# Two-layer gated trunk with indexed top-k attention and Winograd-style output product

A Trainium2 kernel in raw Bass, and a series of changes to it. Each change is traced through the code, then its result is given.

For each of two layers the kernel normalises 512 tokens, transposes them on the tensor engine and multiplies them by weight groups, with every operand split into a rounded high part (scalar) and a remainder (vector) so that three matmul passes replace one. An index branch builds scores in `score`, `topk_round` turns them into a 0 or `FILL` mask, and four attention heads produce `yb_hi` and `yb_lo`. The gated results are summed in `g_b`, and the output projection runs as seven block products over 14 jobs, each added to or subtracted from `x_sb` out of a PSUM bank. Sync streams weight units through four raw slots, and Pool stashes and reloads `x_sb`, loads parameters and issues the accumulating weight loads. Every order across engines is a semaphore count, such as `s_job` per job, `s_wlo` per weight unit and `s_res` per output addition.

## The inputs

The reference program's inputs, by name, type and shape:

~~~text
x: float32 [1, 512, 1024]
norm_g: float32 [2, 1024]
w_in: float32 [2, 1024, 6216]
gate_b: float32 [2, 2, 1024]
a_ln_g: float32 [2, 512]
a_ln_b: float32 [2, 512]
a_ws: float32 [2, 4, 128, 128]
a_bs: float32 [2, 4, 128]
q_norm_g: float32 [2, 128]
k_norm_g: float32 [2, 128]
w_oa: float32 [2, 512, 1024]
w_ob: float32 [2, 512, 1024]
w_out: float32 [2, 1024, 1024]
~~~

## The kernel

This version passes the check below. Parts that the changes do not touch are left out, as marked.

~~~python
from contextlib import ExitStack
import concourse.bass as bass
import numpy as np
from concourse import mybir
from concourse.alu_op_type import AluOpType as ALU
F32 = mybir.dt.float32
F32R = mybir.dt.float32r
ACT = mybir.ActivationFunctionType
AX = mybir.AxisListType
P = 128
DEPTH, SEQ, D = 2, 512, 1024
CHUNK = 64
EPS = 1e-6
ROPE_THETA = 10000.0
A_WIDTH, A_GROUPS = 512, 4
HEADS, DH = 4, 128
IH, ID = 8, 64
TOPK = min(256, SEQ // 4)
SPLITS = dict(u=A_WIDTH, va=A_WIDTH, za=A_WIDTH, q=HEADS * DH, k=HEADS * DH, vb=HEADS * DH, zb=HEADS * DH,
              iq=IH * ID, ik=ID, iw=IH, ga=D, gb=D)
COL = dict(zip(SPLITS, np.cumsum([0] + list(SPLITS.values())[:-1]).tolist()))
IN_WIDTH = sum(SPLITS.values())
TILES = SEQ // P
ORDER = [1, 0, 3, 2]
assert TOPK >= P
KD = D // P
W512 = 512
SMALL = ID + IH
INDEX = IH * ID + SMALL
ROT_I = (IH + 1) * ID
ATT_SCALE = DH ** -0.5
IDX_SCALE = ID ** -0.5 * IH ** -0.5
FILL = -(2.0 ** 126)
TAKEN = -(2.0 ** 127)
SILU_HALF = 0.5
GROUPS = [
# ... lines 37 to 45 left out
N_PARAMS = 5
TOKEN_MAJOR = {"iq", "k", "q", "vb", "va", "out"}
FIRST_JOB = np.cumsum([0] + [g[3] for g in GROUPS]).tolist()
NJOBS = FIRST_JOB[-1]
NQ = 4
RAW = 4
WARM_UP = 18
GBANKS = 3
PRODUCTS = ["a11", "a12", "s5", "s6", "s3", "s4", "a22"]
W_BLOCK = {"a11": (0, 0), "a12": (1, 0), "s5": (0, 1), "s6": (1, 1), "s3": (1, 1), "s4": (0, 1), "a22": (1, 0)}
W_ADDS = {"s5", "s3", "s4", "a22"}
W_HOME = {"a11": (0, 0), "a12": (0, 1), "s5": (1, 0), "s6": (1, 1), "s3": (0, 0), "s4": (1, 0), "a22": (1, 1)}
SUM_BANK = {"a11": (2, 1), "a12": (7, 3), "s5": (5, 6), "s6": (5, 6), "s3": (2, 1), "s4": (2, 1), "a22": (2, 1)}
OPENS = {"a11", "a12", "s5"}
GOES_TO = {"a11": (0, 0, 1), "a12": (0, 0, 1), "s5": (1, 1, -1), "s6": (0, 1, -1), "s3": (0, 1, -1), "s4": (1, 1, -1),
           "a22": (1, 0, 1)}
HALF_K = KD // 2
OUT_G = len(GROUPS) - 1
OUT_U = OUT_G * NQ
UNITS = OUT_U + 2 * len(PRODUCTS)
LATE_UNITS = dict(scalar=[-1, 0, 1, 1, 4, 5, 6, 7, 9, 9], vector=[-1, 1, 2, 3, 5, 6, 7, 8, 9, 10])
def jobs_of(name):
    return [FIRST_JOB[g] + j for g in range(len(GROUPS)) if GROUPS[g][0] == name for j in range(GROUPS[g][3])]
JOB_IQ, JOB_K, JOB_Q, JOB_VB, JOB_VA, JOB_U, JOB_ZB, JOB_ZA, JOB_GA, JOB_OA, JOB_GB, JOB_OB, JOB_OUT = (
    jobs_of(n) for n in ("iq", "k", "q", "vb", "va", "u", "zb", "za", "ga", "oa", "gb", "ob", "out"))
PLAIN = JOB_OUT[0]
BANK_USES = [sum(n % GBANKS == b for n in range(PLAIN)) + (b > 0) for b in range(GBANKS)]
def job_of(name, pos):
    return PLAIN + 2 * PRODUCTS.index(name) + pos
def tiles_of_job(n):
    i, pos = divmod(n - PLAIN, 2)
    name = PRODUCTS[i]
    low, half, sign = GOES_TO[name]
    return name, pos, 2 * low + 1 - pos, half, sign
TILE_DONE = {t: max(n - PLAIN + 1 for n in JOB_OUT if tiles_of_job(n)[2] == t) for t in range(TILES)}
assert [TILE_DONE[t] for t in ORDER] == [9, 10, 13, 14]
AFTER_QI = {JOB_IQ[t] + 2: t for t in range(TILES)}
AFTER_K = {JOB_K[t] + 2: t for t in range(TILES)}
AFTER_Q = {JOB_Q[t] + 2: t for t in range(TILES)}
IDX_STEPS = [(b, h) for b in range(1, TILES) for h in range(IH)]
AFTER_IDX = {6 + n // 2: [n - n % 2, n - n % 2 + 1] for n in range(len(IDX_STEPS))}
AFTER_WS = JOB_VA[2]
LN_TILES = {JOB_ZB[0]: [0, 1], JOB_ZB[1]: [2, 3]}
AFTER_MIX = {JOB_ZB[3]: [0, 1], JOB_ZA[0]: [2, 3]}
ATT_STEPS = [(h, b) for b in range(TILES) for h in range(HEADS)]
_slots = list(range(JOB_ZA[2], JOB_GA[-1] + 1)) + JOB_OA[1::2] + JOB_GB
AFTER_ATT = {_slots[i]: i for i in range(len(ATT_STEPS) + 2)}
SPLIT_YB = {JOB_GB[4]: [0, 1], JOB_GB[5]: [2], JOB_GB[6]: [3]}
assert min(SPLIT_YB) > max(AFTER_ATT)
X_AFTER = {2: [1], 4: [2], 5: [3]}
ROUNDS = TOPK // 8
TOPK_SLOTS = {10: [(1, 1)], 11: [(1, 1)], 12: [(1, 2)], 13: [(1, 2)], 14: [(1, 2)], 15: [(1, 3)], 16: [(1, 3)],
              17: [(1, 2)], 18: [(2, 3)], 19: [(2, 3)], 20: [(2, 3)], 21: [(2, 3)], 22: [(2, 3)],
              23: [(2, 1), (3, 2)], 28: [(3, 2)], 29: [(3, 1)], **{s: [(3, 1)] for s in range(32, 43)}}
class Signal:
    def __init__(self, ctx, nc, name, per_layer, seeded=True):
        self.sem, self.per = ctx.enter_context(nc.semaphore(name)), per_layer
        self.seeded = seeded
    def at(self, layer, n):
        return layer * self.per + (self.per if self.seeded else 0) + n
class Steps:
    def __init__(self, ctx, nc, name):
        self.sem, self.n, self.waited = ctx.enter_context(nc.semaphore(name)), 0, 0
    def link(self, engine, instruction):
        self.mark(instruction)
        self.join(engine)
    def mark(self, instruction):
        self.n += 1
        instruction.then_inc(self.sem, 1)
    def join(self, engine):
        if self.n > self.waited:
            engine.wait_ge(self.sem, self.n)
            self.waited = self.n
    def end_layer(self, engine):
        self.join(engine)
        engine.sem_clear(self.sem)
        self.n = self.waited = 0
def trunk(nc, x, norm_g, w_in, gate_b, a_ln_g, a_ln_b, a_ws, a_bs, q_norm_g, k_norm_g, w_oa, w_ob, w_out,
          ident, rope_cs, out):
    ctx = ExitStack()
    with ctx:
        def sb(name, shape, dt=F32, keep=ctx):
            return keep.enter_context(nc.sbuf_tensor(name, shape, dt))
# ... lines 129 to 155 left out
        with ExitStack() as early:
            q_t = sb("q_t", [P, HEADS, SEQ], keep=early)
            with ExitStack() as inner:
                k_t = sb("k_t", [P, HEADS, SEQ], keep=inner)
            with ExitStack() as inner:
                xn = sb("xn", [P, 2, D], keep=inner)
        yb_lo = sb("yb_lo", [P, HEADS, SEQ], F32R)
        yb_hi = sb("yb_hi", [P, HEADS, SEQ], F32R)
        with ExitStack() as early:
            lng_bc = sb("lng_bc", [P, A_WIDTH], keep=early)
            lnb_bc = sb("lnb_bc", [P, A_WIDTH], keep=early)
            bs_bc = sb("bs_bc", [P, A_GROUPS, P], keep=early)
            ws_raw = sb("ws_raw", [P, A_GROUPS, P], keep=early)
# ... lines 169 to 179 left out
        t_half = sb("t_half", [P, 2, SEQ])
        silu_um = sb("silu_um", [P, (2 * (ROT_I + IH) + 2 * ROT_I) - 2 * SEQ])
        silu_z, um = silu_um[:, 0:SEQ], silu_um[:, SEQ:2 * SEQ]
        rot = sb("rot", [P, ROT_I + ID])
        probs = sb("probs", [P, 2, SEQ])
        probs_t = sb("probs_t", [P, SEQ])
        with ExitStack() as early:
            norm_bc = sb("norm_bc", [P, D], keep=early)
        score = sb("score", [P, sum(P * (b + 1) for b in range(1, TILES))])
        eye = sb("eye", [P, P])
        rope = sb("rope", [P, TILES, DH + ID])
        cq, sq, ci, si = (rope[:, :, a:b] for a, b in
                          ((0, DH // 2), (DH // 2, DH), (DH, DH + ID // 2), (DH + ID // 2, DH + ID)))
        diag = sb("diag", [P, P])
# ... lines 194 to 209 left out
        bank = [ctx.enter_context(nc.psum_tensor(f"bank{i}", [P, W512], F32)) for i in range(8)]
        def sig(name, per, seeded=True):
            return Signal(ctx, nc, name, per, seeded)
        s_x0 = [ctx.enter_context(nc.semaphore(f"x_in{t}")) for t in range(TILES)]
        s_small_in = sig("small_weights_in", 16, False)
        s_norm0 = ctx.enter_context(nc.semaphore("first_norm_in"))
        s_norm = ctx.enter_context(nc.semaphore("second_norm_in"))
# ... lines 217 to 219 left out
        s_wraw = [ctx.enter_context(nc.semaphore(f"weights_raw{i}")) for i in range(RAW)]
        s_wadd = [ctx.enter_context(nc.semaphore(f"weights_added{i}")) for i in range(RAW)]
# ... lines 222 to 225 left out
        s_init = ctx.enter_context(nc.semaphore("tiles_initialised"))
        s_zero = ctx.enter_context(nc.semaphore("zero_tile_written"))
# ... lines 228 to 286 left out
        s_s4 = sig("s4_made", 1)
        s_shi3 = sig("s6_s3_s4_hi_written", 3)
        s_slo3 = sig("s6_s3_s4_lo_written", 3)
        s_out = ctx.enter_context(nc.semaphore("out_stored"))
        s_stash = sig("x_stashed_tiles_01", 16, False)
        s_stash2 = sig("x_stashed_tiles_23", 16, False)
        s_eye = ctx.enter_context(nc.semaphore("identity_in"))
        vec = Steps(ctx, nc, "vector_steps")
        act_ = Steps(ctx, nc, "scalar_steps")
        poo = Steps(ctx, nc, "gpsimd_steps")
        def seed(engine, *signals):
            for s in signals:
                engine.sem_inc(s.sem, s.per)
        block = ctx.enter_context(nc.Block())
        def block_cols(b):
            at = sum(P * (c + 1) for c in range(1, b))
            return slice(at, at + P * (b + 1))
        def weights(g):
            if g == 0:
                return index_hi[:, :, 0:W512], index_lo[:, :, 0:W512]
            return (w_hi1[:], w_lo1[:]) if g % 2 else (w_hi0[:], w_lo0[:])
        def slot_free(layer, g):
            if g >= 2:
                return s_job.at(layer, FIRST_JOB[g - 1])
            return s_job.at(layer, (job_of("s3", 1) + 1 if g == 0 else NJOBS) - NJOBS)
        def raw_slot(layer, u):
            return (layer * UNITS + u) % RAW
        def landed(layer, u):
            slot = raw_slot(layer, u)
            before = [(k, v) for k in range(layer + 1) for v in range(UNITS if k < layer else u + 1)
                      if raw_slot(k, v) == slot and unit_adds(v) == unit_adds(u)]
            return (s_wadd if unit_adds(u) else s_wraw)[slot], 16 * len(before)
        def unit_adds(u):
            return u >= OUT_U and PRODUCTS[(u - OUT_U) // 2] in W_ADDS
        def out_weights(layer, u):
            name, part = PRODUCTS[(u - OUT_U) // 2], (u - OUT_U) % 2
            low, half = W_BLOCK[name]
            row = low * HALF_K * P + 2 * part * P
            return w_out[layer:layer + 1, row:row + 2 * P, half * W512:(half + 1) * W512] \
                .rearrange("a (k p) n -> p (a k) n", p=P)
        def out_home(name):
            region, upper = W_HOME[name]
            k = slice(HALF_K * upper, HALF_K * upper + HALF_K)
            return ((w_hi1, w_lo1) if region else (w_hi0, w_lo0)), k
# ... lines 331 to 340 left out
        def small_view(tile, s):
            return tile[:, 2 * s:2 * s + 2].rearrange("p a (b q) -> p (a b) q", b=2)
        def top(tile, k=slice(0, HALF_K)):
            return tile[:, k, 0:SEQ // 2]
        def bottom(tile, k=slice(0, HALF_K)):
            return tile[:, k, SEQ // 2:SEQ]
        def left_operand(name):
            upper = slice(HALF_K, KD)
            return {"a11": (top(h_hi), top(h_lo)), "a12": (top(h_hi, upper), top(h_lo, upper)),
                    "a22": (bottom(h_hi, upper), bottom(h_lo, upper)), "s5": (bottom(h_hi), bottom(h_lo)),
                    "s6": (small_view(yb_hi, 0), small_view(yb_lo, 0)),
                    "s3": (small_view(yb_hi, 1), small_view(yb_lo, 1)),
                    "s4": (s4_hl[:, 0], s4_hl[:, 1])}[name]
        s5_s4_raw = t_half[:].rearrange("p a (b q) -> p (a b) q", b=2)
        s3_raw = silu_um[:, 0:2 * SEQ].rearrange("p (k q) -> p k q", k=HALF_K)
        SUMS = ["s6", "s3", "s4"]
        def raw_sum(name):
            return {"s6": top(g_b, slice(HALF_K, KD)), "s3": s3_raw, "s4": s5_s4_raw}[name]
        def quarters_in(j, engine):
            g = next(i for i in range(len(GROUPS)) if FIRST_JOB[i] <= j < FIRST_JOB[i + 1])
            if g == OUT_G:
                return [OUT_U + 4 + i for i, job in enumerate(LATE_UNITS[engine]) if job == j - PLAIN]
            slots = [0, 1, 2, 2] if GROUPS[g][3] == NQ else dict(scalar=[0, 1, 2, 3], vector=[1, 2, 4, 5])[engine]
            return [NQ * (g + 1) + qt for qt in range(NQ) if slots[qt] == j - FIRST_JOB[g]]
        @block.sync
        def _(sp):
            def x_in(i):
                t = ORDER[i]
                sp.dma_start(x_sb[:, t, :], x[t * P:(t + 1) * P, :]).then_inc(s_x0[i], 16)
            x_in(0)
            for layer in range(DEPTH):
                for u in range(UNITS):
                    g, qt = divmod(u, NQ)
                    if layer == 0:
                        for i in X_AFTER.get(u, []):
                            x_in(i)
                    if unit_adds(u):
                        continue
                    if layer > 0 or u >= RAW:
                        sp.wait_ge(s_wlo.sem, s_wlo.at(layer, u - RAW + 1))
                    slot = raw_slot(layer, u)
                    if u >= OUT_U:
                        part = out_weights(layer, u)
                    else:
                        name, matrix, col, _ = GROUPS[g]
                        src = dict(w_in=w_in, w_oa=w_oa, w_ob=w_ob)[matrix][layer:layer + 1]
                        if matrix in ("w_oa", "w_ob"):
                            part = src[:, qt * P:(qt + 1) * P, :].rearrange("a p (c n) -> (a p) c n", c=2)
                        else:
                            part = src[:, 2 * qt * P:(2 * qt + 2) * P, col:col + W512] \
                                .rearrange("a (k p) n -> p (a k) n", p=P)
                    sp.dma_start(w_raw[:, slot], part).then_inc(s_wraw[slot], 16)
            for name in ("a12", "s3", "s4", "a22"):
                for pos in range(2):
                    n = job_of(name, pos)
                    _, _, t, half, _ = tiles_of_job(n)
                    cols = slice(half * W512, (half + 1) * W512)
                    sp.wait_ge(s_res.sem, s_res.at(DEPTH - 1, n - PLAIN + 1))
                    sp.dma_start(out[t * P:(t + 1) * P, cols], x_sb[:, t, cols]).then_inc(s_out, 16)
            sp.wait_ge(s_out, 16 * 2 * TILES)
        @block.gpsimd
        def _(pool):
            seed(pool, s_xg, s_cos)
            def small_weights(layer):
                pool.dma_start(s_raw[:], w_in[layer:layer + 1, :, COL["ik"]:COL["ik"] + SMALL]
                               .rearrange("a (k p) n -> p (a k) n", p=P)).then_inc(s_small_in.sem, 16)
            for layer in range(DEPTH):
                l = slice(layer, layer + 1)
                if layer == 0:
                    small_weights(0)
                pool.wait_ge(s_xn.sem, s_xn.at(layer, 1))
                pool.dma_start(rope[:], rope_cs).then_inc(s_rope.sem, 16)
                for dst, src in ((kg_bc, k_norm_g), (qg_bc, q_norm_g)):
                    pool.dma_start(dst[:], src[l].to_broadcast([P, dst.shape[1]])).then_inc(s_kq.sem, 16)
                parameters = [
                    (lng_bc, a_ln_g[l].to_broadcast([P, A_WIDTH])),
# ... lines 417 to 419 left out
                    (gate_raw, gate_b[l].rearrange("a p c -> (a p) c"))]
                pool.wait_ge(s_xn.sem, s_xn.at(layer, 2))
                pool.wait_ge(s_res.sem, s_res.at(layer, 0))
                for t in range(TILES):
                    pool.wait_ge(s_x0[t], 16)
                stash = out.rearrange("(t p) d -> p t d", p=P)
                pool.dma_start(stash[:, 0:2], x_sb[:, 0:2]).then_inc(s_stash.sem, 16)
                pool.wait_ge(s_kq.sem, s_kq.at(layer, 32))
                pool.wait_ge(s_rope.sem, s_rope.at(layer, 16))
# ... lines 429 to 434 left out
                for n in range(TILES):
                    pool.wait_ge(s_stage.sem, s_stage.at(layer, n + 1))
                    b = ORDER[n]
                    first = 0 if b else IH
                    times_cos(n, stage[:, n % 2, first * ID:ROT_I], IH + 1 - first, ID, ci[:, b])
                for n in range(2 * TILES):
                    g_bc = kg_bc if n < TILES else qg_bc
                    tile = stage[:, (TILES + n) % 2, 0:HEADS * DH].rearrange("p (h d) -> p h d", h=HEADS)
                    pool.wait_ge(s_rinv.sem, s_rinv.at(layer, n + 1))
                    poo.link(pool, nc.gpsimd.tensor_tensor(
                        tile, tile, rstd[:, HEADS * n:HEADS * n + HEADS].unsqueeze(2).to_broadcast([P, HEADS, DH]),
                        ALU.mult))
                    nc.gpsimd.tensor_tensor(tile, tile, g_bc[:].unsqueeze(1).to_broadcast([P, HEADS, DH]),
                                            ALU.mult).then_inc(s_xg.sem, 1)
                    pool.wait_ge(s_xg.sem, s_xg.at(layer, n + 1))
                    times_cos(TILES + n, stage[:, (TILES + n) % 2, 0:HEADS * DH], HEADS, DH, cq[:, n % TILES])
                    if n == 0:
                        pool.dma_start(stash[:, 2:4], x_sb[:, 2:4]).then_inc(s_stash2.sem, 16)
                    if n < N_PARAMS:
                        dst, src = parameters[n]
                        pool.dma_start(dst[:], src).then_inc(s_par.sem, 16)
                pool.wait_ge(s_yblo.sem, s_yblo.at(layer, HEADS))
                pool.wait_ge(s_stash.sem, s_stash.at(layer, 16))
                pool.wait_ge(s_stash2.sem, s_stash2.at(layer, 16))
                pool.dma_start(x_sb[:], out.rearrange("(t p) d -> p t d", p=P)).then_inc(s_xback.sem, 16)
                if layer + 1 < DEPTH:
                    pool.dma_start(norm_bc[:], norm_g[layer + 1]).then_inc(s_norm, 16)
                for u in range(OUT_U, UNITS):
                    if u == OUT_U + 8 and layer + 1 < DEPTH:
                        pool.wait_ge(s_sum.sem, s_sum.at(layer, KD))
                        small_weights(layer + 1)
                    if unit_adds(u):
                        slot = raw_slot(layer, u)
                        pool.wait_ge(s_wlo.sem, s_wlo.at(layer, u - RAW + 1))
                        pool.dma_start(w_raw[:, slot], out_weights(layer, u), accum_op=ALU.add) \
                            .then_inc(s_wadd[slot], 16)
                poo.end_layer(pool)
        @block.tensor
        def _(pe):
            seed(pe, s_job, s_xt, s_rott, s_idxp, s_wst, s_mix, s_qk, s_pt, s_pv)
            def transpose_x(layer, t):
                pe.wait_ge(s_xn.sem, s_xn.at(layer, t + 1))
                if t >= 2:
                    pe.wait_ge(s_hlo.sem, s_hlo.at(layer, 2 * (t - 1)))
                for half in range(2):
                    dst = bank[3 + 2 * (t % 2) + half]
                    for k in range(4):
                        kk = 4 * half + k
                        last = nc.tensor.transpose(dst[:, k * P:(k + 1) * P], xn[:, t % 2, kk * P:(kk + 1) * P], eye[:])
                    last.then_inc(s_xt.sem, 1)
            def transpose_rotated(layer, n):
                pe.wait_ge(s_rot.sem, s_rot.at(layer, n + 1))
# ... lines 487 to 495 left out
                if index:
                    last = nc.tensor.transpose(bank[6][:, 0:P], rot[:, IH * ID:IH * ID + 2 * ID], eye[:])
                last.then_inc(s_rott.sem, 1)
            def index_logits(layer, n):
                b, h = IDX_STEPS[n]
# ... lines 501 to 507 left out
            def transpose_ws(layer):
                pe.wait_ge(s_par.sem, s_par.at(layer, 16 * N_PARAMS))
                pe.wait_ge(s_rotc.sem, s_rotc.at(layer, 3 * TILES))
                for g in range(A_GROUPS):
                    last = nc.tensor.transpose(bank[5][:, g * P:(g + 1) * P], ws_raw[:, g], eye[:])
                last.then_inc(s_wst.sem, 1)
# ... lines 514 to 523 left out
            def attend(layer, i):
# ... lines 525 to 542 left out
                if i < len(ATT_STEPS):
# ... lines 544 to 548 left out
                    nc.tensor.matmul(bank[3 + i % 2][:, 0:P * (b + 1)], q_t[:, h, b * P:(b + 1) * P],
                                     k_t[:, h, 0:P * (b + 1)], start=True, stop=True).then_inc(s_qk.sem, 1)
            def three_pass(dst, pairs, ready=None):
                for n, (s_h, s_l, m_h, m_l) in enumerate(pairs):
# ... lines 553 to 558 left out
            def out_job(layer, n):
# ... lines 560 to 566 left out
                    pe.wait_ge(s_yb.sem, s_yb.at(layer, TILES))
                elif name != "s5":
                    before = dict(s6="s5", s3="a11", s4="s3", a22="s4")[name]
                    pe.wait_ge(s_res.sem, s_res.at(layer, job_of(before, pos) - PLAIN + 1))
                (w_hi, w_lo), w_k = out_home(name)
                a_hi, a_lo = left_operand(name)
                for k in range(HALF_K):
                    if pos == 0 and k % 2 == 0:
                        pe.wait_ge(s_wlo.sem, s_wlo.at(layer, OUT_U + 2 * PRODUCTS.index(name) + k // 2 + 1))
                    if name == "a11":
                        pe.wait_ge(s_mlo.sem, s_mlo.at(layer, k // 2 + 1))
                    elif name == "a12":
                        pe.wait_ge(s_mlo.sem, s_mlo.at(layer, (HALF_K + k) // 2 + 1))
                    elif name == "s5":
                        pe.wait_ge(s_s5lo.sem, s_s5lo.at(layer, k // 2 + 1))
                    elif name == "a22":
                        pe.wait_ge(s_blo.sem, s_blo.at(layer, 1))
                    elif name in SUMS and k == 0:
                        pe.wait_ge(s_slo3.sem, s_slo3.at(layer, SUMS.index(name) + 1))
                    wk, first = w_k.start + k, k == 0 and name in OPENS
                    nc.tensor.matmul(dst[:], a_hi[:, k, tok], w_lo[:, wk], start=first, stop=False, skip_group_check=True)
                    nc.tensor.matmul(dst[:], a_lo[:, k, tok], w_hi[:, wk], start=False, stop=False, skip_group_check=True)
                    last = nc.tensor.matmul(dst[:], a_hi[:, k, tok], w_hi[:, wk], start=False, stop=(k == HALF_K - 1),
                                            skip_group_check=True)
                last.then_inc(s_job.sem, 1)
            def job(layer, g, j):
                name = GROUPS[g][0]
# ... lines 594 to 605 left out
                    def ready(k):
                        if j == 0:
                            pe.wait_ge(s_wlo.sem, s_wlo.at(layer, NQ * g + k + 1))
                            pe.wait_ge(done.sem, done.at(layer, k + 1))
# ... lines 610 to 617 left out
                    def ready(k):
                        if j == 0 and k % 2 == 0:
                            pe.wait_ge(s_wlo.sem, s_wlo.at(layer, NQ * g + k // 2 + 1))
                last = three_pass(dst[:], pairs, ready)
                last.then_inc(s_job.sem, 1)
            def index_job(layer, t):
                tok, half = slice(ORDER[t] * P, (ORDER[t] + 1) * P), INDEX // 2
                pe.wait_ge(s_free[t % GBANKS].sem, s_free[t % GBANKS].at(layer, t // GBANKS))
                def products(dst, first, k, width=half):
                    for n, (h, w) in enumerate(((h_hi, index_lo), (h_lo, index_hi), (h_hi, index_hi))):
                        last = nc.tensor.matmul(dst[:, 0:width], h[:, k, tok], w[:, k, first:first + width],
                                                start=(k == 0 and n == 0), stop=(k == KD - 1 and n == 2))
                    return last
                if ORDER[t] == 0:
                    for k in range(KD):
                        if k % (KD // 2) == 0:
                            pe.wait_ge(s_hlo.sem, s_hlo.at(layer, 2 * t + k // (KD // 2) + 1))
                        if k == KD // 2 and t + 1 < TILES:
                            transpose_x(layer, t + 1)
                        last = products(bank[t % GBANKS], IH * ID, k, SMALL)
                    last.then_inc(s_job.sem, 1)
                    return
                for ks in ((range(KD // 2), range(KD // 2, KD)) if t == 0 else (range(KD),)):
                    for k in ks:
                        if k % (KD // 2) == 0:
                            pe.wait_ge(s_hlo.sem, s_hlo.at(layer, 2 * t + k // (KD // 2) + 1))
                        if k == KD // 2 and t + 1 < TILES:
                            transpose_x(layer, t + 1)
                        if t == 0 and k % 2 == 0:
# ... lines 647 to 651 left out
                    for k in ks:
                        if t == 2 and k == KD // 2:
                            transpose_rotated(layer, 0)
                        last = products(bank[7], half, k)
                last.then_inc(s_job.sem, 1)
            pe.wait_ge(s_zero, 1)
            for _ in range(WARM_UP):
                nc.tensor.matmul(bank[6][:, 0:P], probs_t[:, 0:P], probs_t[:, 0:P], start=True, stop=True)
            pe.wait_ge(s_eye, 16)
            transpose_x(0, 0)
            for layer in range(DEPTH):
# ... lines 663 to 688 left out
        def _(act):
# ... lines 690 to 694 left out
            def rounded(layer, u):
                (hi, _), free = home(layer, u)
                sem, value = landed(layer, u)
                act.wait_ge(sem, value)
                act.wait_ge(s_job.sem, free)
                nc.scalar.activation(hi, w_raw[:, raw_slot(layer, u)], ACT.Copy).then_inc(s_whi.sem, 1)
            def merged_hi(layer, pair):
                act.wait_ge(s_sum.sem, s_sum.at(layer, 2 * pair + 2))
                k = slice(2 * pair, 2 * pair + 2)
                nc.scalar.activation(top(h_hi, k), top(g_b, k), ACT.Copy, scale=0.5).then_inc(s_mhi.sem, 1)
            def bottom_hi(layer):
                k = slice(HALF_K, KD)
                act.wait_ge(s_sum.sem, s_sum.at(layer, KD))
                nc.scalar.activation(bottom(h_hi, k), bottom(g_b, k), ACT.Copy, scale=0.5).then_inc(s_bhi.sem, 1)
            def s5_rounded(layer, pair):
                act.wait_ge(s_s5.sem, s_s5.at(layer, pair + 1))
                k = slice(2 * pair, 2 * pair + 2)
                nc.scalar.activation(bottom(h_hi, k), s5_s4_raw[:, k], ACT.Copy, scale=0.5).then_inc(s_s5hi.sem, 1)
# ... lines 713 to 720 left out
            def root(layer, dst, src, scale=1.0):
                return nc.scalar.activation(dst, src, ACT.Sqrt, bias=eps[:], scale=scale)
# ... lines 723 to 814 left out
            def beside(layer, n):
# ... lines 816 to 853 left out
                if n in JOB_OB:
                    d = n - JOB_OB[0]
                    if d == 0:
                        act.wait_ge(s_job.sem, s_job.at(layer, JOB_GB[-1] + 1))
                    if d == KD - 1:
                        s5_rounded(layer, 0)
# ... lines 860 to 870 left out
                if n == JOB_OUT[8]:
                    bottom_hi(layer)
            def x_std(layer, t):
                c = 2 * TILES * HEADS + t
                act.wait_ge(s_res.sem, s_res.at(layer, TILE_DONE[ORDER[t]] - len(JOB_OUT)))
                act.wait_ge(s_x0[t], 16)
                if t == 0:
                    act.wait_ge(s_max.sem, s_max.at(layer, 0))
                act_.link(act, nc.scalar.activation(probs[:].rearrange("p a q -> p (a q)"), x_sb[:, ORDER[t]], ACT.Square, scale=D ** -0.5,
                                                    accum_out=ms[:, c:c + 1]))
                root(layer, std[:, c:c + 1], ms[:, c:c + 1]).then_inc(s_xstd.sem, 1)
            def h_rounded(layer, t):
                used = job_of("s3", 1) if ORDER[t] < TILES // 2 else JOB_OUT[-1]
                act.wait_ge(s_job.sem, s_job.at(layer, used + 1 - NJOBS))
                for half in range(2):
                    act.wait_ge(s_xt.sem, s_xt.at(layer, 2 * t + half + 1))
                    nc.scalar.activation(h_hi[:, 4 * half:4 * half + 4, ORDER[t] * P:(ORDER[t] + 1) * P],
                                         bank[3 + 2 * (t % 2) + half][:].rearrange("p (c q) -> p c q", c=4),
                                         ACT.Copy).then_inc(s_hhi.sem, 1)
            def small_rounded(layer):
                act.wait_ge(s_small_in.sem, s_small_in.at(layer, 16))
                act.wait_ge(s_job.sem, slot_free(layer, 0))
                nc.scalar.activation(index_hi[:, :, W512:INDEX], s_raw[:], ACT.Copy).then_inc(s_shi.sem, 1)
            act.wait_ge(s_init, 1)
            x_std(0, 0)
            for layer in range(DEPTH):
                if layer == 0:
                    rounded(layer, 0)
                    h_rounded(layer, 0)
                    rounded(layer, 1)
                    x_std(layer, 1)
                if layer == 0:
                    small_rounded(layer)
                    rounded(layer, 2)
                    x_std(layer, 2)
                rounded(layer, 3)
                if layer:
                    x_std(layer, 2)
                x_std(layer, 3)
                for n in range(NJOBS):
                    if n + 1 < TILES:
                        h_rounded(layer, n + 1)
                    for u in quarters_in(n, "scalar"):
                        rounded(layer, u)
                    if AFTER_QI.get(n) == 0:
                        rotated_copied(layer, n)
                    evacuate(layer, n)
                    if AFTER_QI.get(n) != 0:
                        rotated_copied(layer, n)
# ... lines 920 to 936 left out
        def _(dve):
# ... lines 938 to 947 left out
            def remainder(layer, u):
                dve.wait_ge(s_whi.sem, s_whi.at(layer, u + 1))
                (hi, lo), _ = home(layer, u)
                nc.vector.tensor_tensor(lo, w_raw[:, raw_slot(layer, u)], hi.bitcast(F32), ALU.subtract) \
                    .then_inc(s_wlo.sem, 1)
# ... lines 953 to 1007 left out
            def topk_round(b, r):
                s = score[:, block_cols(b)]
                vec.link(dve, nc.vector.max(top8[:], s))
                vec.link(dve, nc.vector.match_replace(s, top8[:], s, TAKEN))
                if r == ROUNDS - 1:
                    vec.link(dve, nc.vector.tensor_scalar(s, s, TAKEN, FILL, ALU.not_equal, ALU.mult))
            def attention_scale(layer, i):
                w = P * (ATT_STEPS[i][1] + 1)
                dve.wait_ge(s_exp.sem, s_exp.at(layer, i + 1))
                vec.link(dve, nc.vector.reciprocal(row_inv[:, i:i + 1], row_sum[:, i:i + 1]))
                nc.vector.tensor_scalar(probs[:, i % 2, 0:w], probs[:, i % 2, 0:w], row_inv[:, i:i + 1], None,
                                        ALU.mult).then_inc(s_prob.sem, 1)
# ... lines 1020 to 1031 left out
            def merged_lo(layer, pair):
                k = slice(2 * pair, 2 * pair + 2)
                dve.wait_ge(s_mhi.sem, s_mhi.at(layer, pair + 1))
                nc.vector.scalar_tensor_tensor(top(h_lo, k), top(g_b, k), 0.5, top(h_hi, k).bitcast(F32),
                                               ALU.mult, ALU.subtract).then_inc(s_mlo.sem, 1)
            def bottom_lo(layer):
                k = slice(HALF_K, KD)
                dve.wait_ge(s_bhi.sem, s_bhi.at(layer, 1))
                nc.vector.scalar_tensor_tensor(bottom(h_lo, k), bottom(g_b, k), 0.5, bottom(h_hi, k).bitcast(F32),
                                               ALU.mult, ALU.subtract).then_inc(s_blo.sem, 1)
            def s4_sum(layer):
                dve.wait_ge(s_s6.sem, s_s6.at(layer, 1))
                dve.wait_ge(s_s5lo.sem, s_s5lo.at(layer, HALF_K // 2))
                nc.vector.tensor_tensor(s5_s4_raw, top(g_b), bottom(g_b), ALU.subtract).then_inc(s_s4.sem, 1)
            def s5_sum(layer, pair):
                k, d = (slice(first + 2 * pair, first + 2 * pair + 2) for first in (0, HALF_K))
                dve.wait_ge(s_sum.sem, s_sum.at(layer, HALF_K + 2 * pair + 2))
                nc.vector.tensor_tensor(s5_s4_raw[:, k], bottom(g_b, d), bottom(g_b, k), ALU.subtract) \
                    .then_inc(s_s5.sem, 1)
            def s3_s6_sums(layer):
                upper = slice(HALF_K, KD)
                dve.wait_ge(s_s5.sem, s_s5.at(layer, HALF_K // 2))
                dve.wait_ge(s_mlo.sem, s_mlo.at(layer, KD // 2))
                vec.link(dve, nc.vector.tensor_tensor(s3_raw, s5_s4_raw, top(g_b), ALU.add))
                nc.vector.tensor_tensor(top(g_b, upper), s3_raw, top(g_b, upper), ALU.subtract) \
                    .then_inc(s_s6.sem, 1)
            def s5_remainder(layer, pair):
                k = slice(2 * pair, 2 * pair + 2)
                dve.wait_ge(s_s5hi.sem, s_s5hi.at(layer, pair + 1))
                nc.vector.scalar_tensor_tensor(bottom(h_lo, k), s5_s4_raw[:, k], 0.5, bottom(h_hi, k).bitcast(F32),
                                               ALU.mult, ALU.subtract).then_inc(s_s5lo.sem, 1)
            def sum_remainder(layer, name):
                hi, lo = left_operand(name)
                dve.wait_ge(s_shi3.sem, s_shi3.at(layer, SUMS.index(name) + 1))
                nc.vector.scalar_tensor_tensor(lo, raw_sum(name), -0.5 if name == "s3" else 0.5, hi.bitcast(F32),
                                               ALU.mult, ALU.subtract).then_inc(s_slo3.sem, 1)
            def evacuate(layer, n):
                src, free = bank[n % GBANKS], s_free[n % GBANKS]
# ... lines 1070 to 1090 left out
                                                                 ALU.add, ALU.mult))
                    dve.sem_inc(free.sem, 1)
                    dve.sem_inc(s_zused.sem, 1)
                elif n in JOB_ZA:
                    c = n - JOB_ZA[0]
                    dve.wait_ge(s_tanh.sem, s_tanh.at(layer, 4 + c + 1))
                    vec.link(dve, nc.vector.scalar_tensor_tensor(silu_z, t_half[:, c % 2], 1.0, src[:],
                                                                 ALU.add, ALU.mult))
                    dve.sem_inc(free.sem, 1)
                    dve.sem_inc(s_zused.sem, 1)
                    vec.link(dve, nc.vector.scalar_tensor_tensor(u_a[:, c], silu_z, SILU_HALF, u_a[:, c],
                                                                 ALU.mult, ALU.mult))
                    dve.sem_inc(s_ya.sem, 1)
                elif n in JOB_OA:
                    d = n - JOB_OA[0]
                    dve.wait_ge(s_job.sem, s_job.at(layer, n + 1))
                    dve.wait_ge(s_ga.sem, s_ga.at(layer, d + 1))
                    vec.link(dve, nc.vector.scalar_tensor_tensor(g_a[:, d], g_a[:, d], 1.0, src[:], ALU.add, ALU.mult))
                    dve.sem_inc(free.sem, 1)
                    dve.sem_inc(s_ma.sem, 1)
                elif n in JOB_OB:
                    d = n - JOB_OB[0]
                    dve.wait_ge(s_job.sem, s_job.at(layer, n + 1))
                    dve.wait_ge(s_gb.sem, s_gb.at(layer, d + 1))
                    vec.link(dve, nc.vector.scalar_tensor_tensor(g_b[:, d], g_b[:, d], 1.0, src[:], ALU.add, ALU.mult))
                    dve.sem_inc(free.sem, 1)
                    nc.vector.tensor_tensor(g_b[:, d], g_b[:, d], g_a[:, d], ALU.add).then_inc(s_sum.sem, 1)
                    if d >= 2 and d % 2 == 0:
                        merged_lo(layer, d // 2 - 1)
                    if d == KD - 2:
                        s5_sum(layer, 0)
                    if d == KD - 1:
                        s5_sum(layer, 1)
                        remainder(layer, OUT_U + 4)
                        merged_lo(layer, KD // 2 - 1)
                elif n in JOB_OUT:
                    name, pos, t, half, sign = tiles_of_job(n)
                    dve.wait_ge(s_job.sem, s_job.at(layer, n + 1))
                    if n == PLAIN:
                        dve.wait_ge(s_xback.sem, s_xback.at(layer, 16))
                    part = x_sb[:, t, half * W512:(half + 1) * W512]
                    b = SUM_BANK[name][pos]
                    if n - PLAIN >= 2:
                        dve.wait_ge(s_res.sem, s_res.at(layer, n - PLAIN - 1))
                    nc.vector.tensor_tensor(part, part, bank[b][:], ALU.add if sign > 0 else ALU.subtract) \
                        .then_inc(s_res.sem, 1)
                    if name == "a22":
                        dve.wait_ge(s_res.sem, s_res.at(layer, n - PLAIN + 1))
                        dve.sem_inc(s_free[b].sem, 1)
            def ln_apply(layer, t):
                tile = v_a[:, t]
                vec.link(dve, nc.vector.tensor_scalar(tile, tile, mv[:, t, 0:1], ln_rstd[:, t:t + 1],
                                                      ALU.subtract, ALU.mult))
                vec.link(dve, nc.vector.tensor_tensor(tile, tile, lng_bc[:], ALU.mult))
                nc.vector.tensor_tensor(tile, tile, lnb_bc[:], ALU.add).then_inc(s_ln.sem, 1)
            def beside(layer, n):
                for i in AFTER_IDX.get(n, []):
# ... lines 1148 to 1188 left out
            def x_normalised(layer, t):
                c = 2 * TILES * HEADS + t
                dve.wait_ge(s_xstd.sem, s_xstd.at(layer, t + 1))
                vec.link(dve, nc.vector.reciprocal(rstd[:, c:c + 1], std[:, c:c + 1]))
                if t >= 2:
                    dve.wait_ge(s_xt.sem, s_xt.at(layer, 2 * (t - 1)))
                nc.vector.scalar_tensor_tensor(xn[:, t % 2], x_sb[:, ORDER[t]], rstd[:, c:c + 1], norm_bc[:],
                                               ALU.mult, ALU.mult).then_inc(s_xn.sem, 1)
            def h_remainder(layer, t):
                for half in range(2):
                    dve.wait_ge(s_hhi.sem, s_hhi.at(layer, 2 * t + half + 1))
                    dst = slice(4 * half, 4 * half + 4), slice(ORDER[t] * P, (ORDER[t] + 1) * P)
                    nc.vector.tensor_tensor(h_lo[:, dst[0], dst[1]],
                                            bank[3 + 2 * (t % 2) + half][:].rearrange("p (c q) -> p c q", c=4),
                                            h_hi[:, dst[0], dst[1]].bitcast(F32), ALU.subtract) \
                        .then_inc(s_hlo.sem, 1)
            def first_tile(layer):
                dve.wait_ge(s_norm if layer else s_norm0, 16)
                x_normalised(layer, 0)
            def small_remainder(layer):
                dve.wait_ge(s_shi.sem, s_shi.at(layer, 1))
                nc.vector.tensor_tensor(index_lo[:, :, W512:INDEX], s_raw[:], index_hi[:, :, W512:INDEX].bitcast(F32),
                                        ALU.subtract).then_inc(s_slo.sem, 1)
            first_tile(0)
            for layer in range(DEPTH):
                if layer == 0:
                    remainder(layer, 0)
                    h_remainder(layer, 0)
                    remainder(layer, 1)
                if layer == 0:
                    small_remainder(layer)
                    x_normalised(layer, 1)
                    remainder(layer, 2)
                remainder(layer, 3)
                done = {b: 0 for b in range(1, TILES)}
                def topk(n):
                    for b, count in TOPK_SLOTS.get(n, []):
                        for _ in range(count):
                            topk_round(b, done[b])
                            done[b] += 1
# ... lines 1229 to 1273 left out
def rope_tables(dim):
    inv = (ROPE_THETA ** (-np.arange(0, dim, 2, dtype=np.float64) / dim)).astype(np.float32)
    ang = np.arange(SEQ, dtype=np.float32)[:, None] * inv[None, :]
    cos, sin = np.cos(ang), np.sin(ang)
    lay = lambda a: a.reshape(TILES, P, dim // 2).transpose(1, 0, 2)
    return lay(cos), lay(sin)
def kernel(x, norm_g, w_in, gate_b, a_ln_g, a_ln_b, a_ws, a_bs, q_norm_g, k_norm_g, w_oa, w_ob, w_out):
# ... lines 1281 to 1290 left out
    aps = {k: nc.dram_tensor(f"in_{k}", v.shape, F32, kind="ExternalInput").ap() for k, v in arrays.items()}
    out = nc.dram_tensor("out", (SEQ, D), F32, kind="ExternalOutput").ap()
# ... lines 1293 to 1296 left out
~~~

## The check

Each version is built for the chip and then run in the instruction-level simulator with its race detector on. The run must end, and the outputs must be finite and agree with the reference within bounds. A version can fail by a data race (a PSUM bank conflict among them), a semaphore race, a deadlock, NaN or inf, wrong values, a read of memory that it has not written, or a refusal by the build. The simulator fills memory that was never written with NaN and refuses most reads of bytes that still belong to an earlier tile.

## Change 1, to the kernel above

~~~diff
--- before.py
+++ after.py
@@ -457,12 +457,14 @@
                 pool.wait_ge(s_stash.sem, s_stash.at(layer, 16))
                 pool.wait_ge(s_stash2.sem, s_stash2.at(layer, 16))
                 pool.dma_start(x_sb[:], out.rearrange("(t p) d -> p t d", p=P)).then_inc(s_xback.sem, 16)
-                if layer + 1 < DEPTH:
-                    pool.dma_start(norm_bc[:], norm_g[layer + 1]).then_inc(s_norm, 16)
                 for u in range(OUT_U, UNITS):
                     if u == OUT_U + 8 and layer + 1 < DEPTH:
                         pool.wait_ge(s_sum.sem, s_sum.at(layer, KD))
                         small_weights(layer + 1)
+                    if u == UNITS - 2 and layer + 1 < DEPTH:
+                        pool.wait_ge(s_s5lo.sem, s_s5lo.at(layer, HALF_K // 2))
+                        pool.wait_ge(s_slo3.sem, s_slo3.at(layer, 2))
+                        pool.dma_start(norm_bc[:], norm_g[layer + 1]).then_inc(s_norm, 16)
                     if unit_adds(u):
                         slot = raw_slot(layer, u)
                         pool.wait_ge(s_wlo.sem, s_wlo.at(layer, u - RAW + 1))
@@ -472,6 +474,7 @@
         @block.tensor
         def _(pe):
             seed(pe, s_job, s_xt, s_rott, s_idxp, s_wst, s_mix, s_qk, s_pt, s_pv)
+            pe.wait_ge(s_eye, 16)
             def transpose_x(layer, t):
                 pe.wait_ge(s_xn.sem, s_xn.at(layer, t + 1))
                 if t >= 2:
@@ -879,10 +882,10 @@
                 act_.link(act, nc.scalar.activation(probs[:].rearrange("p a q -> p (a q)"), x_sb[:, ORDER[t]], ACT.Square, scale=D ** -0.5,
                                                     accum_out=ms[:, c:c + 1]))
                 root(layer, std[:, c:c + 1], ms[:, c:c + 1]).then_inc(s_xstd.sem, 1)
-            def h_rounded(layer, t):
+            def h_rounded(layer, t, halves=range(2)):
                 used = job_of("s3", 1) if ORDER[t] < TILES // 2 else JOB_OUT[-1]
                 act.wait_ge(s_job.sem, s_job.at(layer, used + 1 - NJOBS))
-                for half in range(2):
+                for half in halves:
                     act.wait_ge(s_xt.sem, s_xt.at(layer, 2 * t + half + 1))
                     nc.scalar.activation(h_hi[:, 4 * half:4 * half + 4, ORDER[t] * P:(ORDER[t] + 1) * P],
                                          bank[3 + 2 * (t % 2) + half][:].rearrange("p (c q) -> p c q", c=4),
@@ -896,20 +899,20 @@
             for layer in range(DEPTH):
                 if layer == 0:
                     rounded(layer, 0)
-                    h_rounded(layer, 0)
+                    h_rounded(layer, 0, [0])
                     rounded(layer, 1)
+                    h_rounded(layer, 0, [1])
+                    small_rounded(layer)
                     x_std(layer, 1)
                 if layer == 0:
-                    small_rounded(layer)
                     rounded(layer, 2)
-                    x_std(layer, 2)
                 rounded(layer, 3)
-                if layer:
-                    x_std(layer, 2)
-                x_std(layer, 3)
+                x_std(layer, 2)
                 for n in range(NJOBS):
                     if n + 1 < TILES:
                         h_rounded(layer, n + 1)
+                    if n == 0:
+                        x_std(layer, 3)
                     for u in quarters_in(n, "scalar"):
                         rounded(layer, u)
                     if AFTER_QI.get(n) == 0:
@@ -1194,8 +1197,8 @@
                     dve.wait_ge(s_xt.sem, s_xt.at(layer, 2 * (t - 1)))
                 nc.vector.scalar_tensor_tensor(xn[:, t % 2], x_sb[:, ORDER[t]], rstd[:, c:c + 1], norm_bc[:],
                                                ALU.mult, ALU.mult).then_inc(s_xn.sem, 1)
-            def h_remainder(layer, t):
-                for half in range(2):
+            def h_remainder(layer, t, halves=range(2)):
+                for half in halves:
                     dve.wait_ge(s_hhi.sem, s_hhi.at(layer, 2 * t + half + 1))
                     dst = slice(4 * half, 4 * half + 4), slice(ORDER[t] * P, (ORDER[t] + 1) * P)
                     nc.vector.tensor_tensor(h_lo[:, dst[0], dst[1]],
@@ -1213,10 +1216,11 @@
             for layer in range(DEPTH):
                 if layer == 0:
                     remainder(layer, 0)
-                    h_remainder(layer, 0)
+                    h_remainder(layer, 0, [0])
                     remainder(layer, 1)
+                    small_remainder(layer)
+                    h_remainder(layer, 0, [1])
                 if layer == 0:
-                    small_remainder(layer)
                     x_normalised(layer, 1)
                     remainder(layer, 2)
                 remainder(layer, 3)
~~~

The change delays the next layer's norm_bc load behind s_s5lo and s_slo3, adds an s_eye wait at the tensor engine's start, and reorders the h_rounded, h_remainder, small-weight and x_std calls. Two things are to be checked: whether the added s_s5lo and s_slo3 waits are always met without needing work queued behind them, and whether the scalar and vector orders around x_std(layer, 3) form no wait cycle.

`s5_remainder` gives `s_s5lo` its two counts, and `sum_remainder(layer, "s3")` gives `s_slo3` its second. Both operands are sums of `g_b` and read no output weight. Behind the new waits Pool holds units `OUT_U + 12` and `OUT_U + 13`, both a22, which `LATE_UNITS` hands to scalar at job 9 and to vector at jobs 9 and 10, counted from `PLAIN`. Job 4 needs `s_s5lo` at 2, job 8 needs `s_slo3` at 2, and vector's `evacuate` of job 8 waits for that job. `first_tile(1)` needs nine `s_res` counts, so its `s_norm` wait also stands after job 8. Nothing behind the waits feeds either count.

`x_std(layer, 3)` now follows `h_rounded(layer, 1)`, which waits for `s_xt` at 3 and 4. Its consumer `x_normalised(layer, 3)` already waits for `s_xt` at 2*(3-1) = 4, so nothing new is put ahead of it. In layer 0 vector takes the small weights before half 1 and scalar after it, but those scalar steps wait only on loads, `s_xt` and seeded counts. The early `s_eye` wait delays 18 warm-up matmuls, which increment nothing. No cycle forms.

Verdict: it passes the check.

Result: the version passed the check.

## Change 2, on top of change 1

~~~diff
--- before.py
+++ after.py
@@ -290,6 +290,8 @@
         s_out = ctx.enter_context(nc.semaphore("out_stored"))
         s_stash = sig("x_stashed_tiles_01", 16, False)
         s_stash2 = sig("x_stashed_tiles_23", 16, False)
+        s_half = ctx.enter_context(nc.semaphore("last_job_first_half"))
+        s_halfres = ctx.enter_context(nc.semaphore("last_tile_halves_added"))
         s_eye = ctx.enter_context(nc.semaphore("identity_in"))
         vec = Steps(ctx, nc, "vector_steps")
         act_ = Steps(ctx, nc, "scalar_steps")
@@ -394,10 +396,16 @@
                 for pos in range(2):
                     n = job_of(name, pos)
                     _, _, t, half, _ = tiles_of_job(n)
+                    if n == JOB_OUT[-1]:
+                        for c in range(2):
+                            cols = slice(half * W512 + c * 2 * P, half * W512 + (c + 1) * 2 * P)
+                            sp.wait_ge(s_halfres, c + 1)
+                            sp.dma_start(out[t * P:(t + 1) * P, cols], x_sb[:, t, cols]).then_inc(s_out, 16)
+                        continue
                     cols = slice(half * W512, (half + 1) * W512)
                     sp.wait_ge(s_res.sem, s_res.at(DEPTH - 1, n - PLAIN + 1))
                     sp.dma_start(out[t * P:(t + 1) * P, cols], x_sb[:, t, cols]).then_inc(s_out, 16)
-            sp.wait_ge(s_out, 16 * 2 * TILES)
+            sp.wait_ge(s_out, 16 * (2 * TILES + 1))
         @block.gpsimd
         def _(pool):
             seed(pool, s_xg, s_cos)
@@ -457,14 +465,12 @@
                 pool.wait_ge(s_stash.sem, s_stash.at(layer, 16))
                 pool.wait_ge(s_stash2.sem, s_stash2.at(layer, 16))
                 pool.dma_start(x_sb[:], out.rearrange("(t p) d -> p t d", p=P)).then_inc(s_xback.sem, 16)
+                if layer + 1 < DEPTH:
+                    pool.dma_start(norm_bc[:], norm_g[layer + 1]).then_inc(s_norm, 16)
                 for u in range(OUT_U, UNITS):
                     if u == OUT_U + 8 and layer + 1 < DEPTH:
                         pool.wait_ge(s_sum.sem, s_sum.at(layer, KD))
                         small_weights(layer + 1)
-                    if u == UNITS - 2 and layer + 1 < DEPTH:
-                        pool.wait_ge(s_s5lo.sem, s_s5lo.at(layer, HALF_K // 2))
-                        pool.wait_ge(s_slo3.sem, s_slo3.at(layer, 2))
-                        pool.dma_start(norm_bc[:], norm_g[layer + 1]).then_inc(s_norm, 16)
                     if unit_adds(u):
                         slot = raw_slot(layer, u)
                         pool.wait_ge(s_wlo.sem, s_wlo.at(layer, u - RAW + 1))
@@ -474,7 +480,6 @@
         @block.tensor
         def _(pe):
             seed(pe, s_job, s_xt, s_rott, s_idxp, s_wst, s_mix, s_qk, s_pt, s_pv)
-            pe.wait_ge(s_eye, 16)
             def transpose_x(layer, t):
                 pe.wait_ge(s_xn.sem, s_xn.at(layer, t + 1))
                 if t >= 2:
@@ -573,6 +578,19 @@
                     pe.wait_ge(s_res.sem, s_res.at(layer, job_of(before, pos) - PLAIN + 1))
                 (w_hi, w_lo), w_k = out_home(name)
                 a_hi, a_lo = left_operand(name)
+                if layer == DEPTH - 1 and n == JOB_OUT[-1]:
+                    for c in range(2):
+                        cols = slice(c * 2 * P, (c + 1) * 2 * P)
+                        for k in range(HALF_K):
+                            wk = w_k.start + k
+                            nc.tensor.matmul(dst[:, cols], a_hi[:, k, tok], w_lo[:, wk, cols], start=False, stop=False,
+                                             skip_group_check=True)
+                            nc.tensor.matmul(dst[:, cols], a_lo[:, k, tok], w_hi[:, wk, cols], start=False, stop=False,
+                                             skip_group_check=True)
+                            last = nc.tensor.matmul(dst[:, cols], a_hi[:, k, tok], w_hi[:, wk, cols], start=False,
+                                                    stop=(k == HALF_K - 1), skip_group_check=True)
+                        last.then_inc(s_half if c == 0 else s_job.sem, 1)
+                    return
                 for k in range(HALF_K):
                     if pos == 0 and k % 2 == 0:
                         pe.wait_ge(s_wlo.sem, s_wlo.at(layer, OUT_U + 2 * PRODUCTS.index(name) + k // 2 + 1))
@@ -640,7 +658,7 @@
                         last = products(bank[t % GBANKS], IH * ID, k, SMALL)
                     last.then_inc(s_job.sem, 1)
                     return
-                for ks in ((range(KD // 2), range(KD // 2, KD)) if t == 0 else (range(KD),)):
+                for ks in ((range(0, 4), range(4, 6), range(6, 8)) if t == 0 else (range(KD),)):
                     for k in ks:
                         if k % (KD // 2) == 0:
                             pe.wait_ge(s_hlo.sem, s_hlo.at(layer, 2 * t + k // (KD // 2) + 1))
@@ -1128,6 +1146,17 @@
                         merged_lo(layer, KD // 2 - 1)
                 elif n in JOB_OUT:
                     name, pos, t, half, sign = tiles_of_job(n)
+                    if layer == DEPTH - 1 and n == JOB_OUT[-1]:
+                        dve.wait_ge(s_res.sem, s_res.at(layer, n - PLAIN))
+                        for c in range(2):
+                            if c == 0:
+                                dve.wait_ge(s_half, 1)
+                            else:
+                                dve.wait_ge(s_job.sem, s_job.at(layer, n + 1))
+                            part = x_sb[:, t, half * W512 + c * 2 * P:half * W512 + (c + 1) * 2 * P]
+                            nc.vector.tensor_tensor(part, part, bank[SUM_BANK[name][pos]][:, c * 2 * P:(c + 1) * 2 * P],
+                                                    ALU.add).then_inc(s_halfres, 1)
+                        return
                     dve.wait_ge(s_job.sem, s_job.at(layer, n + 1))
                     if n == PLAIN:
                         dve.wait_ge(s_xback.sem, s_xback.at(layer, 16))
~~~

The change computes, adds and stores the last output job in two column halves, splits the first index_job into three k ranges, and restores the earlier norm_bc load and s_eye wait. Two things are to be checked: whether the vector add released by s_half is safe beside matmuls still writing bank[1], and whether the early returns leave every needed wait and the s_res, s_job and s_out counts intact.

`SUM_BANK["a22"]` is (2, 1), so the last job, pos 1, accumulates in `bank[1]`. Its first half issues 4 x 3 = 12 matmuls into columns 0 to 255, the last of which increments `s_half`. Twelve more follow into columns 256 to 511 with no wait between. Vector's first add waits for `s_half` at 1 and reads `bank[1]` columns 0 to 255 on all 128 partitions; only its second add waits for `s_job`. The read can therefore overlap matmul writes to the same bank. The Trainium skill's PSUM page says that two engines on one bank and quadrant collide even at disjoint columns, so the chip would then raise an error and could return wrong data.

The counts hold. `s_job` still rises once, at c = 1. The skipped `s_blo` wait was taken by pos 0 on the same queue, and the `s_wlo` waits belong to pos 0. The final `s_res` count is missing, but this job's stores wait on `s_halfres` at 1 and 2. Seven whole stores and two halves give 9 x 16, as `s_out` asks. The bank conflict alone fails the version.

Verdict: it fails with a data race.

Result: the version failed with a data race.

~~~text
PsumBankConflict: PSUM bank conflict (core 0): DVE READ(bank1) and the earlier PE WRITE(bank1) both use PSUM bank 1, partitions 0-31, and nothing orders them: the earlier instruction is PE instruction #3686 and engine DVE is only synchronized with PE instructions through #3674. Two engines may not access one 2048-byte PSUM bank within the same 32-partition quadrant at the same time, reads included and whether or not their bytes overlap (here partitions 0-127 on PE and 0-127 on DVE): the bank is one single-ported RAM per partition and the hardware does not arbitrate. On trn2 the NEFF runs to completion and NRT reports TRAINIUM_NC_ERROR_TYPE_PSUM_COLLISION (NRT_EXEC_COMPLETED_WITH_ERR, code 1004), a colliding read can return corrupted data and a colliding Activation or DVE write is mostly dropped; measured for every pairing of a PE write, an Activation read or write and a DVE read or write in one block, clean across quadrants and across banks. Order the two with a semaphore wait, or put them on different banks. (neuron-cc's scheduler fences such pairs, in a pass concourse does not run; Tile serializes the accesses to each PSUM bank.)
[cut]
~~~

## Change 3, to the kernel above

~~~diff
--- before.py
+++ after.py
@@ -1052,13 +1052,13 @@
                 upper = slice(HALF_K, KD)
                 dve.wait_ge(s_s5.sem, s_s5.at(layer, HALF_K // 2))
                 dve.wait_ge(s_mlo.sem, s_mlo.at(layer, KD // 2))
-                vec.link(dve, nc.vector.tensor_tensor(s3_raw, s5_s4_raw, top(g_b), ALU.add))
-                nc.vector.tensor_tensor(top(g_b, upper), s3_raw, top(g_b, upper), ALU.subtract) \
+                vec.link(dve, nc.vector.tensor_tensor(top(g_b), bottom(g_b), top(g_b), ALU.add))
+                nc.vector.tensor_tensor(top(g_b, upper), top(g_b), top(g_b, upper), ALU.subtract) \
                     .then_inc(s_s6.sem, 1)
             def s5_remainder(layer, pair):
                 k = slice(2 * pair, 2 * pair + 2)
                 dve.wait_ge(s_s5hi.sem, s_s5hi.at(layer, pair + 1))
-                nc.vector.scalar_tensor_tensor(bottom(h_lo, k), s5_s4_raw[:, k], 0.5, bottom(h_hi, k).bitcast(F32),
+                nc.vector.scalar_tensor_tensor(bottom(h_lo, k), bottom(g_b, k), 0.5, bottom(h_hi, k).bitcast(F32),
                                                ALU.mult, ALU.subtract).then_inc(s_s5lo.sem, 1)
             def sum_remainder(layer, name):
                 hi, lo = left_operand(name)
@@ -1094,11 +1094,11 @@
                 elif n in JOB_ZA:
                     c = n - JOB_ZA[0]
                     dve.wait_ge(s_tanh.sem, s_tanh.at(layer, 4 + c + 1))
-                    vec.link(dve, nc.vector.scalar_tensor_tensor(silu_z, t_half[:, c % 2], 1.0, src[:],
+                    vec.link(dve, nc.vector.scalar_tensor_tensor(silu_z[:], t_half[:, c % 2], 1.0, src[:],
                                                                  ALU.add, ALU.mult))
                     dve.sem_inc(free.sem, 1)
                     dve.sem_inc(s_zused.sem, 1)
-                    vec.link(dve, nc.vector.scalar_tensor_tensor(u_a[:, c], silu_z, SILU_HALF, u_a[:, c],
+                    vec.link(dve, nc.vector.scalar_tensor_tensor(u_a[:, c], silu_z[:], SILU_HALF, u_a[:, c],
                                                                  ALU.mult, ALU.mult))
                     dve.sem_inc(s_ya.sem, 1)
                 elif n in JOB_OA:
~~~

The change makes s3_s6_sums write its first sum into top(g_b), has it and s5_remainder read bottom(g_b) instead of s5_s4_raw, and indexes silu_z with [:]. Two things are to be checked: whether bottom(g_b) holds at those reads the s5 difference that s5_rounded takes from s5_s4_raw, and whether s3_raw holds the s3 sum when sum_remainder reads it through raw_sum.

`s5_sum` writes its difference into `s5_s4_raw[:, k]`, which is `t_half`; it only reads `bottom(g_b, d)` and `bottom(g_b, k)`. No printed step stores that difference in `g_b`, so `bottom(g_b, k)` still holds the plain gated sum for k 0 to 3. `s5_rounded` makes the high part from 0.5 times `s5_s4_raw`, while `s5_remainder` now forms 0.5 times `bottom(g_b, k)` minus that high part. High plus low is therefore 0.5 times `bottom(g_b, k)`, not half the difference, and product s5 multiplies the wrong matrix. The semaphores still order every step, so nothing stops the run.

`s3_raw` is the first 1024 columns of `silu_um`. The replaced line was its writer; the sum now lands in `top(g_b)`, with `bottom(g_b)` in place of the s5 difference. `raw_sum("s3")` still returns `s3_raw`, whose first 512 columns are `silu_z`, which the `JOB_ZA` jobs write. `sum_remainder` makes high plus low equal -0.5 times that stale data. The s6 sum and `s4_sum` also read the overwritten `top(g_b)`. The `silu_z[:]` spelling names the same columns. The outputs carry wrong values.

Verdict: it gives wrong values.

Result: the version gave wrong values.

~~~text
output 0 (1, 512, 1024): relative error 1.755e+00 (under 2e-2 is asked for); farthest at (0, 379, 900): -453.243408203125 for 252.0691375732422
~~~

## Change 4, on top of change 1

~~~diff
--- before.py
+++ after.py
@@ -457,14 +457,12 @@
                 pool.wait_ge(s_stash.sem, s_stash.at(layer, 16))
                 pool.wait_ge(s_stash2.sem, s_stash2.at(layer, 16))
                 pool.dma_start(x_sb[:], out.rearrange("(t p) d -> p t d", p=P)).then_inc(s_xback.sem, 16)
+                if layer + 1 < DEPTH:
+                    pool.dma_start(norm_bc[:], norm_g[layer + 1]).then_inc(s_norm, 16)
                 for u in range(OUT_U, UNITS):
                     if u == OUT_U + 8 and layer + 1 < DEPTH:
                         pool.wait_ge(s_sum.sem, s_sum.at(layer, KD))
                         small_weights(layer + 1)
-                    if u == UNITS - 2 and layer + 1 < DEPTH:
-                        pool.wait_ge(s_s5lo.sem, s_s5lo.at(layer, HALF_K // 2))
-                        pool.wait_ge(s_slo3.sem, s_slo3.at(layer, 2))
-                        pool.dma_start(norm_bc[:], norm_g[layer + 1]).then_inc(s_norm, 16)
                     if unit_adds(u):
                         slot = raw_slot(layer, u)
                         pool.wait_ge(s_wlo.sem, s_wlo.at(layer, u - RAW + 1))
@@ -474,7 +472,6 @@
         @block.tensor
         def _(pe):
             seed(pe, s_job, s_xt, s_rott, s_idxp, s_wst, s_mix, s_qk, s_pt, s_pv)
-            pe.wait_ge(s_eye, 16)
             def transpose_x(layer, t):
                 pe.wait_ge(s_xn.sem, s_xn.at(layer, t + 1))
                 if t >= 2:
@@ -640,7 +637,7 @@
                         last = products(bank[t % GBANKS], IH * ID, k, SMALL)
                     last.then_inc(s_job.sem, 1)
                     return
-                for ks in ((range(KD // 2), range(KD // 2, KD)) if t == 0 else (range(KD),)):
+                for ks in ((range(0, 4), range(4, 6), range(6, 8)) if t == 0 else (range(KD),)):
                     for k in ks:
                         if k % (KD // 2) == 0:
                             pe.wait_ge(s_hlo.sem, s_hlo.at(layer, 2 * t + k // (KD // 2) + 1))
~~~

The change issues the next norm_bc load right after the x_sb reload, drops the tensor engine's opening s_eye wait, and splits the first index_job into three k ranges. Two things are to be checked: whether bank[0] and bank[7] each accumulate all eight k once, with s_hlo and s_wlo waited on before use, and whether every read of score is finished when the norm_bc load starts.

For t = 0 the ranges are 0 to 3, 4 to 5 and 6 to 7, so each of the eight k occurs once in the `bank[0]` loop and once in the `bank[7]` loop. `start` is true only at k = 0 and `stop` only at k = 7, and a start clears bits in its own bank alone, so interleaving the banks loses nothing. `s_hlo` is waited on at k = 0 and 4, and the `k % 2 == 0` guard fires at 0, 2, 4 and 6, ahead of the `bank[7]` loop over the same k. Only `bank[7]` at k = 4 and 5 moves ahead of k = 6, and its inputs were admitted at k = 4.

`topk_round` leaves a 0 or `FILL` mask in `score`, and a step's mask must be applied before its exponentials exist. Each `yb_lo` head holds all 512 tokens, hence four finished steps, and `assert min(SPLIT_YB) > max(AFTER_ATT)` puts the splits after all 16. Pool passes `s_yblo` at `HEADS` first, so no `score` read remains. `first_tile` waits for `s_norm`, and an `s_eye` wait still precedes `transpose_x(0, 0)`.

Verdict: it passes the check.

Result: the version passed the check.
